# A change to a kernel

A Trainium2 kernel in raw Bass. Each change is traced through the code before it is run; then its result is given, and at the end why.

## The inputs

From the reference program:

~~~python
D_MODEL = 1024
BATCH = 1
SEQ = 256
DEPTH = 2
GRID_W = 64
CTX_LEN = 256
N_EVEN = (DEPTH + 1) // 2
N_ODD = DEPTH // 2
EPS = 1e-6
ROPE_HEAD_DIM = 64
ROPE_FREQS = ROPE_HEAD_DIM // 4
ROPE_BASE = 10000.0
SC_WIDTH = D_MODEL // 2
DA_HEADS = 4
DA_HEAD_DIM = ROPE_HEAD_DIM
DA_V_DIM = 2 * DA_HEAD_DIM
DA_QK_WIDTH = DA_HEADS * 2 * DA_HEAD_DIM
DA_WIDTH = DA_HEADS * DA_V_DIM
Q_BLOCK = 128
EVEN_SPLITS = (SC_WIDTH, 2 * SC_WIDTH, 3 * SC_WIDTH, 3 * SC_WIDTH + DA_QK_WIDTH, 3 * SC_WIDTH + 2 * DA_QK_WIDTH)
EVEN_IN = 3 * SC_WIDTH + 2 * DA_QK_WIDTH + DA_WIDTH
EVEN_OUT = SC_WIDTH + DA_WIDTH
POOL_WINDOWS = (2, 4, 8, 16)
POOL_RADII = tuple(w // 2 for w in POOL_WINDOWS)
POOL_GROUPS = 4
POOL_WIDTH = D_MODEL // 2
POOL_GROUP_DIM = POOL_WIDTH // POOL_GROUPS
RET_HEADS = 4
RET_QK_DIM = ROPE_HEAD_DIM
RET_V_DIM = 2 * RET_QK_DIM
RET_QK_WIDTH = RET_HEADS * RET_QK_DIM
RET_WIDTH = RET_HEADS * RET_V_DIM
RET_CHUNK = 128
ODD_OUT = POOL_WIDTH + RET_WIDTH
CHUNK = 64
def setup_inputs(seed=0):
    out = dict(first_inputs(seed))
    for name, value in second_inputs(seed + 1).items():
        if name != "x":
            out[name + "_2"] = value
    return out
def setup_inputs(seed=0):
    import zlib
    import numpy as np
    out = dict(_drawn_inputs(seed))
    spreads = {}
    factors = {'da_q_norm': 8.0,
     'da_k_norm': 8.0,
     'da_lq1': 8.0,
     'da_lk1': 8.0,
     'da_lq2': 8.0,
     'da_lk2': 8.0,
     'da_subln_g': 5.304,
     'pool_scale': 5.709,
     'ret_gn_g': 8.0,
     'ffn_conv_b': 8.0,
     'gdn_norm_w_2': 8.0,
     'hgrn_lb_logits_2': 8.0,
     'hgrn_norm_w_2': 8.0,
     'gla_w_gk2_2': 3.185,
     'gla_b_gk_2': 8.0,
     'gla_norm_w_2': 22.282}
    for name, (base, spread) in spreads.items():
        noise = np.random.default_rng([zlib.crc32(name.encode()), seed]).standard_normal(out[name].shape)
        drawn = base * np.exp(spread * noise) if base else spread * noise
        out[name] = __import__('jax').numpy.asarray(drawn.astype(out[name].dtype))
    for name, factor in factors.items():
        out[name] = (out[name] * factor).astype(out[name].dtype)
    return out
~~~

## The kernel

This version passes the check below. Parts that the changes do not touch are left out, as marked.

~~~python
from collections import deque
from contextlib import ExitStack
import numpy as np
import concourse.bass as bass
from concourse import mybir
P = 128
D = 1024
KT = D // P
F = 2816
FT = F // P
T = 256
CW = 2048
UW = 1024
NS = 8
SLACK = 1.0
SOON = 1
HELD = 5
EPS = 1e-6
LN_EPS = 1e-5
DN_ALPHA = 8.0 ** 0.25
# ... lines 21 to 60 left out
CORE = [("ident", 128), ("n1", 16), ("n2", 16), ("modb", 96), ("fcw", 132), ("fcb", 44), ("scw", 12),
# ... lines 62 to 68 left out
    at, out = 0, {}
# ... lines 70 to 76 left out
    def set(self, tok):
        self.tok = tok
class Bank(Ev):
    def set(self, bank, tok):
        self.bank, self.tok = bank, tok
# ... lines 82 to 95 left out
class Core:
    def __init__(self, nc, ctx):
# ... lines 98 to 101 left out
        self.by_name = {"s_" + e: s for e, s in self.sem.items()}
        self.n = {e: 0 for e in self.eng}
        self.seen = {e: {} for e in self.eng}
# ... lines 105 to 110 left out
        self.t = {e: 0.0 for e in self.eng}
        self.t["dma"] = 0.0
        self.clock = 0.0
        self.when = {}
        self.pump = lambda now, soon: None
        self.urgent = 0
    def flat(self, w):
        if w is None:
            return
        if isinstance(w, Ev):
            assert w.tok is not None
# ... lines 122 to 137 left out
        self.when[tok] = self.t[e] + 0.12
# ... lines 139 to 148 left out
    def v(self, f, *a, w=(), **kw):
        self.wait("v", w)
        self.t["v"] += 0.08 + self.size(a, kw) / 960
        return self.done("v", f(*a, **kw))
    def a(self, f, *a, w=(), **kw):
        self.wait("a", w)
        self.t["a"] += 0.15 + self.size(a, kw) / 1200
        return self.done("a", f(*a, **kw))
    def g(self, f, *a, w=(), **kw):
        self.wait("g", w)
        self.t["g"] += 0.3 + self.size(a, kw) / 470
        return self.done("g", f(*a, **kw))
    def mm(self, out, lhsT, rhs, start, stop, w=(), inc=False):
        self.wait("pe", w)
        n = self.size([out], {})
        self.t["pe"] += max(n, 256) / 2400 if rhs.dtype == F32R else max(n, 128) / 600
        ins = self.nc.tensor.matmul(out, lhsT, rhs, start=start, stop=stop)
        return self.done("pe", ins) if inc else None
    def tr(self, out, in_, ident, w=(), inc=False):
# ... lines 168 to 186 left out
        self.when[tok] = self.t["dma"] + 0.5
    def last(self):
        return [("s_" + e, self.n[e]) for e in ("pe", "v", "a", "g")]
    def fence(self, engines=("pe", "v", "a", "g")):
        now = self.last()
        for e in engines:
            self.wait(e, [t for t in now if t[0] != "s_" + e])
    def bank(self):
        while not self.banks.idle:
            self.force()
        b, toks = self.banks.take()
        self.wait("pe", toks)
        return b
    def close(self, b, toks):
        self.banks.give(b, toks)
    def spawn(self, gen, low=False, first=False):
        task = [gen, (), low]
        self.tasks.insert(0 if first else len(self.tasks), task)
        self.step(task)
    def step(self, task):
        try:
            task[1] = next(task[0])
        except StopIteration:
            self.tasks.remove(task)
    def ready(self, need):
        at, want = 0.0, {}
# ... lines 213 to 223 left out
    def unset(self, x):
        if isinstance(x, Ev):
            if x.tok is None:
# ... lines 227 to 232 left out
    def poll(self):
        again = True
        while again:
            again = False
            now = max(self.t["pe"], self.clock)
            if not self.urgent:
                self.pump(now, True)
            for task in sorted(self.tasks, key=lambda task: task[2]):
                at = self.ready(task[1])
                if at is not None and at <= now and not (task[2] and self.t["v"] > now + SLACK):
                    self.step(task)
                    again = True
                    break
        self.pump(max(self.t["pe"], self.clock), False)
    def force(self):
        best = None
        for task in sorted(self.tasks, key=lambda task: task[2]):
            at = self.ready(task[1])
            if at is not None:
                if task[2]:
                    at = max(at, self.t["v"]) + 1.2
                if best is None or at < best[0]:
                    best = (at, task)
        assert best is not None, "no task can go on"
# ... lines 257 to 263 left out
    def drain(self):
        while any(not task[2] for task in self.tasks):
            self.poll()
            if any(not task[2] for task in self.tasks):
                self.force()
class Scope:
# ... lines 270 to 275 left out
    def sb(self, name, shape, dt=F32):
        self.k.ntensor += 1
        return self.st.enter_context(self.k.nc.sbuf_tensor(f"{name}_{self.k.ntensor}", shape, dt))
    def both(self, name, shape):
        at = self.k.nc.sbuf_base
# ... lines 281 to 288 left out
class Stream:
    def __init__(self, k, W, plan):
        self.k, self.W, self.on_mod = k, W, {}
        at = k.nc.sbuf_base
# ... lines 293 to 295 left out
        self.items = []
        for j, (kind, key, i) in enumerate(plan):
            self.items += [(j, 0), (j, 1)] if kind == "w" else [(j, None)]
        self.plan = plan
        self.at = [n for n, (j, h) in enumerate(self.items) if h is not None]
        self.keys = [plan[self.items[n][0]][1] for n in self.at]
        self.loaded = 0
        self.freed = {}
        self.issued = Evs()
        self.made = self.taken = 0
        self.tok = {}
        self.load()
        k.pump = self.ahead
    def landed(self, n):
        return (self.sems[n % NS], 16 * (n // NS + 1))
    def load(self):
        k = self.k
        while self.loaded < len(self.items) and (self.loaded < NS or self.loaded - NS in self.freed):
            n = self.loaded
            j, h = self.items[n]
            k.wait("sp", self.freed.get(n - NS))
            slot = self.raw[:, n % NS]
            if h is None:
# ... lines 319 to 321 left out
            k.nc.sync.dma_start(dst, src).then_inc(k.by_name[self.sems[n % NS]], 16)
            k.moved(dst, self.landed(n), k.t["sp"])
            self.loaded += 1
            self.issued[n].set(())
            if h is None:
                k.spawn(self.other(n), True)
    def other(self, n):
        yield [self.landed(n)]
        kind, layer, i = self.plan[self.items[n][0]]
        slot = self.raw[:, n % NS].rearrange("p h c -> p (h c)")
        self.freed[n] = yield from self.on_mod[kind](layer, i, slot, self.landed(n))
        self.load()
    def pump(self, upto, now=None):
        k, nc = self.k, self.k.nc
        while self.made < len(self.at) and self.made <= upto:
            n = self.at[self.made]
# ... lines 338 to 340 left out
            if now is not None and (k.when[landed] > now or (self.made > self.taken + SOON and k.t["v"] > now + SLACK)):
# ... lines 342 to 346 left out
            self.tok[self.made] = [ta, tv]
            self.made += 1
# ... lines 349 to 357 left out
    def ahead(self, now, soon):
        if self.k.urgent:
            self.pump(self.made if self.k.t["v"] < now - 0.3 else self.taken, now)
        else:
            self.pump(self.taken + SOON if soon else len(self.at), now)
# ... lines 363 to 368 left out
def as3(k, out, xh, xl, wh, wl, first, last, w=(), inc=False):
    k.mm(out, xh, wh, first, False, w=w)
    k.mm(out, xh, wl, False, False)
    return k.mm(out, xl, wh, False, last, inc=inc)
def ws3(k, out, wh, wl, xh, xl, first, last, w=(), inc=False):
    k.mm(out, wh, xh, first, False, w=w)
    k.mm(out, wh, xl, False, False)
    return k.mm(out, wl, xh, False, last, inc=inc)
# ... lines 377 to 414 left out
def down(k, st, key, nk, x, xtok, evac, ready=None):
    bs = [[k.bank(), k.bank()] for _ in range(2)]
    us = {}
    def part(kt, tile, hf, inc):
        wh, wl, wt = st.parts(us[kt])
        k.until(xtok(kt, tile))
        xh, xl = x(kt, tile)
# ... lines 422 to 431 left out
        for hf in range(2):
# ... lines 433 to 449 left out
def fused_block(nc, W, x_in, ctx_in, core_in, b1_in, l1_in, c2_in, ln_in, mexp_in, out, stop=99):
    with ExitStack() as ctx:
        k = Core(nc, ctx)
        V, A, G = nc.vector, nc.scalar, nc.gpsimd
        CO, ncore = offsets(CORE)
        core = ctx.enter_context(nc.sbuf_tensor("core", [P, ncore], F32))
        xt = ctx.enter_context(nc.sbuf_tensor("xt", [P, 4, D], F32))
        half = ctx.enter_context(nc.sbuf_tensor("half", [P, 16], F32))
# ... lines 458 to 469 left out
        def finish(xt, toks):
            k.until(toks)
            k.wait("sp", [k.dma("sp", out[i], xt[:, i], w=toks) for i in range(2)])
# ... lines 473 to 478 left out
        def settle():
            k.drain()
            now = k.last()[1:]
            k.fence(("v", "a", "g"))
            return now
        def urgent(evs):
            def settled():
                yield evs
                k.urgent -= 1
            k.urgent += 1
            k.spawn(settled())
# ... lines 490 to 512 left out
        def up_first(key, H, htok, tiles, raw):
# ... lines 514 to 522 left out
            def turn(f):
# ... lines 524 to 527 left out
                for i in range(per):
                    for tile in sorted(tiles):
                        c = i * ntok + tile * P
                        t = k.tr(k.ps[b][:, c:c + P], raw[:, tile, (f + i) * P:(f + i + 1) * P], ident, w=need,
# ... lines 532 to 540 left out
        def ffn_up(s, key, H, htok, hh, hl, place, layer):
# ... lines 542 to 544 left out
            def act(f, first, second):
                yield [first, slots]
                i, old = slots.take()
                ab, sg = tmp[:, i, 0], tmp[:, i, 1]
                ps = k.ps[first.bank][:, first.at:first.at + T]
                if layer is None:
                    ts = k.a(A.activation, sg, ps, ACT.Silu, w=[first, old, first.share])
                    part_done(first, ts)
                else:
                    w_ = [C("fcw", layer * 66 + tap * 22 + f, 1) for tap in range(3)]
                    ta = k.a(A.activation, ab, ps, ACT.Identity, bias=C("fcb", layer * 22 + f, 1), scale=w_[1],
                             w=[first, old, first.share])
# ... lines 557 to 562 left out
                    part_done(first, tv)
                    yield [tv]
                    ts = k.a(A.activation, sg, ab, ACT.Silu, w=[tv])
                yield [ts, second]
                b, t = second.bank, second.tok
                tv = k.v(V.tensor_tensor, ab, sg, k.ps[b][:, 0:T], op=ALU.mult, w=[ts, t, old])
# ... lines 569 to 583 left out
        with Scope(k, fenced=True) as s1:
            at_s1 = nc.sbuf_base
            BO, nb1 = offsets(B1)
# ... lines 587 to 595 stand in the diff
            def B(name, i=0, n=None):
                at, size = BO[name]
                return b1[:, at + i:at + (i + n if n else size)]
            d_x, d_b1 = Evs(), Ev()
# ... lines 600 to 603 left out
            k.spawn(arrivals((), [(d_x[2 + i], xt[:, 2 + i], ctx_in[i]) for i in range(2)]))
            k.spawn(arrivals([st.issued[11]], [(d_x[i], xt[:, i], x_in[i]) for i in range(2)] + [(d_b1, b1[:, :], b1_in)]))
            t_half = k.v(V.memset, half[:, :], -0.5)
# ... lines 607 to 626 left out
            def by_rows(layer, i, raw, landed):
                for r in range(2):
                    col = 2 * i + r
                    part = col // 8
                    for who in range(2):
                        yield [t_silu[who]]
                        if part < need[layer][who]:
                            t = k.v(V.tensor_tensor_reduce, out=junk[:, len(t_junk) % 2], in0=raw[:, r * D:(r + 1) * D],
                                    in1=silu_c[:, who], scale=1.0, scalar=0.0, op0=ALU.mult, op1=ALU.add,
                                    accum_out=mod[:, layer, who, col:col + 1], w=[landed, t_silu[who], t_junk[-2:-1]])
# ... lines 637 to 641 left out
            def by_columns(layer, i, raw, landed):
                g, first = i // 2, i % 2 == 0
                if first:
# ... lines 645 to 647 left out
                for kt in range(4):
                    t = k.mm(k.ps[mrow[g].bank][0:2, :], ccol[:, :, i % 2 * 4 + kt], raw[:, kt * 512:(kt + 1) * 512],
                             first and kt == 0, not first and kt == 3, w=[landed, t_scol], inc=kt == 3)
                if not first:
                    k.spawn(turned(g, t))
                return t
            def turned(g, t):
# ... lines 655 to 659 left out
                for j in range(4):
                    tt = k.tr(k.ps[b][:, 2 * j:2 * j + 2], mrows[:, g, j * P:(j + 1) * P], ident[0:2, 0:2], w=[ta, d_core],
# ... lines 662 to 666 left out
                t_mod["half", g].set(tv)
            t_mod[0, 1].set([t_mod["half", 0], t_mod["half", 1]])
# ... lines 669 to 678 left out
            def norm_mod(layer, first, norm, tiles, xtok):
                n = stats[0]
                stats[0] += 1
                tA, tS = Evs(), Evs()
                h = {t: Halves([Ev(), Ev()]) for t in tiles}
                def columns():
                    yield [t_mod[layer, first], t_mod[layer, first + 1]]
                    for who in sorted({t // 2 for t in tiles}, reverse=True):
# ... lines 687 to 702 stand in the diff
                    wm = [tA[who], tS[who]]
                    yield [tx, d_core, k.banks, k.banks]
                    b0, b1 = k.bank(), k.bank()
                    t0 = flips(b0, [xh[:, j] for j in range(4)], [tx, d_core])
                    t1 = flips(b1, [xh[:, j] for j in range(4, 8)], ())
                    yield [t0, wm]
                    for j in range(4):
                        tv = k.v(V.tensor_scalar, y[:, j], k.ps[b0][:, j * P:(j + 1) * P],
                                 sc[:, j:j + 1], sh[:, j:j + 1], ALU.mult, ALU.add, w=[t0, wm])
                    k.close(b0, [tv])
                    for j in range(4, 8):
                        ta = k.a(A.activation, y[:, j], k.ps[b1][:, (j - 4) * P:(j - 3) * P],
                                 ACT.Identity, bias=sh[:, j:j + 1], scale=sc[:, j:j + 1], w=[t1, wm])
                    k.close(b1, [ta])
                    for hf, tk in enumerate((tv, ta)):
                        yield [tk]
                        rows_ = slice(hf * 4, hf * 4 + 4)
                        h[t][hf].set(split(k, y[:, rows_], Hh[:, rows_, cols], Hl[:, rows_, cols], [tk]))
                k.spawn(columns())
                for t in tiles:
                    k.spawn(tile_(t))
                return h
            def gate_tiles(layer, part, whos, old):
                toks = Evs()
                def rows_(who):
# ... lines 728 to 730 left out
                    last = []
                    for hf in range(2):
# ... lines 733 to 741 left out
                        last.append(ta)
                    toks[who].set(last)
# ... lines 744 to 746 left out
            def add_gated():
                slots = Slots(2)
                evs = Evs()
                def add(tile, hf, b, t, tg):
# ... lines 751 to 757 left out
                    tx = k.v(V.tensor_tensor, xt[:, tile, cols], xt[:, tile, cols], gtmp[:, i], op=ALU.add, w=[tv])
                    slots.give(i, [tx])
                    evs[tile, hf].set(tx)
# ... lines 761 to 763 left out
            def rotated(x8, z8, s8, tn):
                tz = []
                for hf in range(2):
                    for r in range(2):
                        tz.append(k.v(V.tensor_tensor, z8[:, :, r, hf], x8[:, :, r, 1 - hf],
                                      s8[:, r, hf].unsqueeze(1).to_broadcast([P, 8, 16]), op=ALU.mult, w=tn))
                return tz
            quarters = lambda a: a.rearrange("p (h r y f) -> p h r y f", h=8, r=2, y=2)
            with Scope(k, fenced=True) as s:
                kT = s.sb("kT", [P, 4, 512])
# ... lines 774 to 780 stand in the diff
                prod = s.sb("prod", [P, 2, 64])
                raw, rot = (grows[:, i].rearrange("p (t c) -> p t c", t=2) for i in range(2))
# ... lines 783 to 787 left out
                ub = s.sb("ub", [P, 2, 258])
                cg = s.sb("cg", [P, 2, 256])
                E_ = Evs()
                def tables():
# ... lines 792 to 803 left out
                    for i in range(2):
                        tl = k.v(V.tensor_tensor_reduce, out=prod[:, i], in0=B(("lq1", "lq2")[i]),
                                 in1=B(("lk1", "lk2")[i]), scale=1.0, scalar=0.0, op0=ALU.mult, op1=ALU.add,
                                 accum_out=lamt[:, i:i + 1], w=[d_b1])
# ... lines 808 to 810 left out
                    te = k.a(A.activation, lamt[:, 2:4], lamt[:, 0:2], ACT.Exp, w=[tl])
                    yield [te]
                    t1 = k.v(V.tensor_tensor, lamt[:, 4:5], lamt[:, 3:4], lamt[:, 2:3], op=ALU.subtract, w=[te])
# ... lines 814 to 817 left out
                def head_norm(which, tile, b, t):
                    yield [t, qs]
                    i, old = qs.take()
                    ta = k.a(A.activation, zz[:, i], k.ps[b][:, :], ACT.Square, w=[t, old])
                    tr = k.a(A.copy, raw[:, i], k.ps[b][:, :], w=[old])
                    k.close(b, [tr])
                    yield [ta]
                    tv = k.v(V.tensor_reduce, sst[:, i, 0], e8(zz[:, i]), axis=AX, op=ALU.add, w=[ta, old])
                    tg = k.g(G.tensor_scalar, sst[:, i, 1], sst[:, i, 0], 1.0 / 64, EPS, ALU.mult, ALU.add, w=[tv])
                    tg = k.g(G.tensor_tensor, sst[:, i, 2], sst[:, i, 1], half[:, 0:8], op=ALU.pow, w=[tg])
                    yield [tg, tr]
                    r8, o8 = e8(raw[:, i]), e8(rot[:, i])
                    tn = k.v(V.tensor_tensor, r8, r8, sst[:, i, 2].unsqueeze(2).to_broadcast([P, 8, 64]),
                             op=ALU.mult, w=[tg, tr])
                    yield [tn, E_["tab", which]]
                    if tile < 2:
                        s8 = tab[:, which, 1, tile].rearrange("p (r y f) -> p r y f", r=2, y=2)
                        tz = rotated(quarters(raw[:, i]), quarters(zz[:, i]), s8, [tn, E_["tab", which], tv])
# ... lines 836 to 838 left out
                        to = k.v(V.tensor_tensor, rot[:, i], rot[:, i], zz[:, i], op=ALU.add, w=[to, tz])
# ... lines 840 to 849 left out
                    if which:
                        te = k.a(A.copy, kT[:, :, cols], bank4(b), w=[tt])
                    else:
                        t0 = k.a(A.copy, qT[0:64, 0, :, cols], bank4(b)[0:64], w=[tt, E_["z"]])
                        te = k.a(A.copy, qT[64:128, 1, :, cols], bank4(b)[64:128])
# ... lines 855 to 864 left out
                def head(tile, h, ob, prev):
# ... lines 866 to 873 left out
                    for m in range(2):
                        tp.append(k.mm(k.ps[bs[m]][:, 0:nk], qT[:, m, h, tile * P:(tile + 1) * P],
# ... lines 876 to 884 left out
                    for m in range(2):
                        tp[m] = k.a(A.activation, pr[:, i, m, 0:nk], k.ps[bs[m]][:, 0:nk], ACT.Exp,
                                    bias=sm[:, i, 2 + m:3 + m], scale=0.125, accum_out=sm[:, i, 4 + m:5 + m],
# ... lines 888 to 913 left out
                def attention(tile):
                    E_["ob", tile] = Bank()
                    yield [E_["q", tile], k.banks, E_["last", tile]]
# ... lines 917 to 922 left out
                    E_["last", {2: 3, 3: 0, 0: 1, 1: None}[tile]].set(())
# ... lines 924 to 926 left out
                    ta = k.a(A.activation, osq, k.ps[ob][:, :], ACT.Square, w=[to, old])
# ... lines 928 to 930 left out
                    tg = k.g(G.tensor_scalar, ost[:, tile, 4:8], ost[:, tile, 0:4], 1.0 / P, EPS, ALU.mult, ALU.add,
                             w=[tv])
                    tg = k.g(G.tensor_tensor, ost[:, tile, 8:12], ost[:, tile, 4:8], half[:, 0:4], op=ALU.pow, w=[tg])
# ... lines 934 to 943 left out
                    yield [tt]
                    cols = slice(tile * P, (tile + 1) * P)
                    E_["y", tile].set(k.a(A.copy, qT[:, 0, :, cols], bank4(b), w=[tt]))
                    k.close(b, [E_["y", tile]])
                cs = Slots(1)
                t_u0 = k.g(G.memset, ub[:, :, :], 0.0)
                seqs = lambda a: a.rearrange("p (s c) -> p s c", s=2)
                def conv_tile(i, bc, tc, bx, bb):
                    yield [tc, cs]
                    j, old = cs.take()
                    tc = k.a(A.copy, cg[:, :, :], seqs(k.ps[bc][:, :]), w=[tc, old])
                    k.close(bc, [tc])
                    yield [tc, bx]
                    tu = k.v(V.tensor_tensor, ub[:, :, 1:257], cg[:, :, :], seqs(k.ps[bx.bank][:, :]), op=ALU.mult,
                             w=[bx, tc, t_u0, old])
                    k.close(bx.bank, [tu])
                    yield [tu]
                    tv = k.v(V.tensor_scalar, cg[:, :, :], ub[:, :, 0:256], C("scw", i, 1), None, ALU.mult,
                             w=[tu, d_core])
                    for tap in (1, 2):
                        yield [tv]
                        tv = k.v(V.scalar_tensor_tensor, cg[:, :, :], ub[:, :, tap:tap + 256],
                                 C("scw", tap * 4 + i, 1), cg[:, :, :], ALU.mult, ALU.add, w=[tv])
                    yield [tv, bb]
                    tv = k.v(V.tensor_tensor, yc[:, i], cg[:, :, :].rearrange("p s c -> p (s c)"),
                             k.ps[bb.bank][:, :], op=ALU.mult, w=[tv, bb])
                    k.close(bb.bank, [tv])
                    cs.give(j, [tv])
                    E_["yc", i].set(tv)
                E_["z"].set(k.g(G.memset, qT[:, :], 0.0))
                k.spawn(tables())
                spawn_qk = lambda which: lambda tile, b, t: k.spawn(head_norm(which, tile, b, t))
                as_group(k, st, "ev_qkv", H, t_h, order, evac=spawn_qk(1))
                as_group(k, st, "ev_qkv", H, t_h, order, evac=spawn_qk(0))
                E_["last", 2].set(())
                for tile in order:
                    k.spawn(attention(tile))
                as_group(k, st, "ev_qkv", H, t_h, order, evac=evac_v)
# ... lines 982 to 989 left out
                def cat(src, rows_, need, ev):
                    for tile in order:
# ... lines 992 to 997 left out
                k.spawn(cat(qT[:, 0], slice(4, 8), lambda tile: [E_["y", tile]], t_att))
                tg = gate_tiles(0, 2, (0, 1), [E_[n, t] for n in "qk" for t in order])
                start, t_x = add_gated()
                t_cat = {t: Halves([t_conv[t], t_att[t]]) for t in order}
                go = start(tg)
                evac = lambda hf: lambda tile, b, t: go(tile, hf, b, t)
# ... lines 1004 to 1010 stand in the diff
            with Scope(k, fenced=True) as s:
                hid = s.sb("hid", [P, FT, 512])
# ... lines 1013 to 1016 left out
                def act(f, first, second):
                    yield [first, slots]
# ... lines 1019 to 1021 left out
                    b, t = first.bank, first.tok
# ... lines 1023 to 1031 left out
                    ts = k.a(A.activation, sg, ab, ACT.Silu, w=[tv])
                    yield [ts, second]
                    tv = k.v(V.tensor_tensor, hid[:, f], sg, k.ps[second.bank][:, :], op=ALU.mult, w=[ts, second])
# ... lines 1035 to 1037 left out
                firsts = up_first("up0", H, t_h, order, hid[:, 10:14])
                ht = [t_h[t] for t in order]
# ... lines 1040 to 1044 left out
                old = [t_x[t] for t in order]
# ... lines 1046 to 1057 left out
                def part(hf, kt, tile, inc):
                    n = hf * FT + kt
                    if kt % 2 == 0 and tile == order[0]:
# ... lines 1061 to 1068 left out
                    if tile == order[-1]:
# ... lines 1070 to 1073 left out
                for hf in range(2):
                    bs = {t: k.bank() for t in order}
                    held = KT if hf else 0
                    for kt in range(FT - held):
                        for tile in order:
                            part(hf, kt, tile, tile == order[-1])
# ... lines 1080 to 1092 left out
            with Scope(k, fenced=True) as s:
# ... lines 1094 to 1112 left out
                qTp = s.sb("qTp", [P, 4, T])
# ... lines 1114 to 1116 left out
                S = s.sb("S", [P, 4, P])
# ... lines 1118 to 1157 left out
                def evac_qk(tile, b, t):
# ... lines 1159 to 1171 left out
                    tr = k.a(A.copy, rawq[:, tile], k.ps[b][:, :], w=[t])
# ... lines 1173 to 1175 left out
                    tz = rotated(quarters(rawq[:, tile]), quarters(zq[:, tile]), s8, [tr])
# ... lines 1177 to 1235 left out
                def scores(h, obs):
# ... lines 1237 to 1239 left out
                    for j in range(2):
                        tt = k.mm(k.ps[b][:, j * T:(j + 1) * T], kTp[:, h // 2, j * P:(j + 1) * P], qTp[:, h], True,
# ... lines 1242 to 1256 left out
                def outputs(tile, obs):
# ... lines 1258 to 1262 left out
                    ta = k.a(A.activation, yr[:, tile], k.ps[ob][:, :], ACT.Square, w=[to, E_["qdT", 0], E_["qdT", 1]])
# ... lines 1264 to 1266 left out
                    tg = k.g(G.tensor_scalar, ost[:, tile, 4:8], ost[:, tile, 0:4], 1.0 / P, EPS, ALU.mult, ALU.add,
                             w=[tv])
                    tg = k.g(G.tensor_tensor, ost[:, tile, 8:12], ost[:, tile, 4:8], half[:, 0:4], op=ALU.pow,
# ... lines 1270 to 1283 left out
                def pooling(g):
# ... lines 1285 to 1301 left out
                        tv = k.v(V.tensor_scalar, cat[:, g + r], k.ps[b][:, r * T:(r + 1) * T], C("psc", g + r, 1),
                                 None, ALU.mult, w=[tt, [E_["o", i, h] for i in range(2) for h in range(4)]])
# ... lines 1304 to 1310 stand in the diff
                as_group(k, st, "od_in", H, t_h, order, evac=lambda *a: k.spawn(evac_v(*a)))
                obs = [Bank(), Bank()]
# ... lines 1313 to 1318 left out
                t_pe = k.last()[0]
# ... lines 1320 to 1329 left out
                tg = gate_tiles(1, 2, (0,), [E_["S"], [E_[n, t] for n in ("T", "qdT") for t in range(2)]])
                start, t_x = add_gated()
                after = []
                def ready():
                    settle()
                    after.append(norm_mod(1, 3, "n2", [0, 1], t_x))
                    urgent([after[0][t] for t in range(2)])
# ... lines 1337 to 1341 left out
            if stop == 3:
                return finish(xt, [t_x[t] for t in range(2)])
            with Scope(k, fenced=True) as s:
# ... lines 1345 to 1349 left out
                first, d_c2 = Evs(), Ev()
                c2 = nc.alloc_sbuf_tensor_at("c2", [P, offsets(C2)[1]], F32, offset=at_s1)
                def ready():
                    d_c2.set(k.dma("sp", c2[:, :], c2_in, w=settle()))
                    for tile in range(2):
                        for hf in range(2):
                            k.spawn(to_H(xt, tile, hf, [t_x[tile][hf]], first), first=True)
                    urgent([first[tile, hf] for tile in range(2) for hf in range(2)])
# ... lines 1358 to 1360 left out
            if stop == 4:
                return finish(xt, [t_x[t] for t in range(2)])
        with Scope(k) as s2:
# ... lines 1364 to 1368 left out
            stat = s2.sb("lnstat", [P, 2, 16])
            lng, lnb = xt[:, 2], xt[:, 3]
            HF = [slice(0, 512), slice(512, 1024)]
# ... lines 1372 to 1379 left out
            def spawn(f):
                return lambda *a: k.spawn(f(*a))
# ... lines 1382 to 1394 left out
            def down_ln(key, nk, x, xtok, d_ln, x_old):
                ht, done = Evs(), Evs()
                banks = {(tile, hf): Bank() for tile in range(2) for hf in range(2)}
                def norm(tile):
                    xr = [xt[:, tile, c] for c in HF]
                    tb = []
                    for hf in range(2):
                        bk = banks[tile, hf]
                        yield [bk]
                        tx = k.v(V.scalar_tensor_tensor, xr[hf], xr[hf], DN_ALPHA, k.ps[bk.bank][:, :], ALU.mult, ALU.add,
# ... lines 1405 to 1411 left out
                    te = k.v(V.tensor_scalar, stat[:, tile, 14:15], stat[:, tile, 13:14], LN_EPS, None, ALU.add, w=[ta])
# ... lines 1413 to 1458 left out
            def gates_(s, gate, norm, dv, after):
                ev = Evs()
                def f(hf):
                    def g(tile, b, t):
                        g_ = gate[:, tile, HF[hf]]
                        yield [t]
                        tr = k.a(A.copy, g_, k.ps[b][:, :], w=[t])
                        k.close(b, [tr])
                        yield [tr, after]
                        ta = k.a(A.activation, g_, g_, ACT.Silu, w=[tr])
                        yield [ta]
                        g4 = g_.rearrange("p (h d) -> p h d", d=dv)
                        ev[tile, hf].set(k.v(V.tensor_tensor, g4, g4, norm.unsqueeze(1).to_broadcast([P, 512 // dv, dv]),
                                             op=ALU.mult, w=[ta]))
                    return spawn(g)
                return f, ev
            def small_proj(s, name, i, htok):
# ... lines 1476 to 1478 left out
                ts = split(k, w, wh[:, :], wl[:, :], [d_c2])
# ... lines 1480 to 1487 left out
            def bounds():
# ... lines 1489 to 1494 left out
                ts = []
# ... lines 1496 to 1514 left out
            def gdn(j, t_h, d_ln, x_old):
                with Scope(k, fenced=True) as s:
# ... lines 1517 to 1522 left out
                    X, Y = (s.sb(n, [P, 2, 8, P]) for n in "XY")
# ... lines 1524 to 1626 left out
                    def conv_g(which, h, b, t, dst):
# ... lines 1628 to 1632 left out
                        tx = [k.a(A.activation, tap3[:, i, n - 1, n:T], ps[:, 0:T - n], ACT.Identity, scale=w_[3 - n], w=[old])
# ... lines 1634 to 1655 left out
                    def inverse(c, q):
                        kh = lambda h: kf[:, q * 4 + h, c * P:(c + 1) * P]
                        r_ = lambda r: sm[:, r, c, q * 4:q * 4 + 4]
# ... lines 1659 to 1673 left out
                        tr = k.g(G.tensor_tensor, r_(8), r_(7), cst[:, 1, 0:4], op=ALU.pow, w=[t1, t_cst])
# ... lines 1675 to 1827 left out
                    def second(q):
# ... lines 1829 to 1831 left out
                        need = [E_["EG", q], E_["AT", 1, q], E_["q2", 1, q]]
# ... lines 1833 to 1852 left out
                    def outputs(c, q):
                        need = [E_["AT", c, q], E_["Z", c, q]]
# ... lines 1855 to 1869 left out
                    gates, t_gate = gates_(s, gate, Q("gnw", j * P, P), P, exps)
                    as_group(k, st, f"gdn{j}_z0", H, t_h, [0, 1], evac=gates(0))
                    k.spawn(decays(*small_proj(s, "wba", j, htok)))
                    for q in range(2):
                        if j == 0:
                            tz = k.g(G.memset, X[:, q], 0.0, w=k.last()[:1])
                            zeroed[q] = [k.dma("a", whole_way(xy_way[q, n]), X[:, q], w=[tz]) for n in range(2)]
                        k.spawn(diagonals(q))
                    for c, q in CQ:
                        k.spawn(inverse(c, q))
                    convolved(1, f"gdn{j}_k", [kf[:, 0:4], kf[:, 4:8]])
# ... lines 1881 to 1896 left out
                    E_["proj"].set(k.last()[0])
                    return down_ln(f"gdn{j}_out", KT, x_H, lambda kt, tile: hn[tile, kt // 4], d_ln, x_old)
            def decayed(s, nh, g, t_g, qf, kf, vt, t_qk, t_v, gate, t_gate, hn, proj, E, old):
                dv = D // nh
                per = 512 // dv
                mexp = s.sb("mexp", [P, 12 * P], F32R)
                AT = s.sb("AT", [P, 2, 4, P])
                AX1 = gtmp[:, 0].rearrange("p (i h t) -> p i h t", i=2, h=2)
                sq = s.sb("osq", [P, 512], BF16)
# ... lines 1906 to 1910 left out
                d_m = k.dma("sp", stage, mexp_in, w=k.last())
# ... lines 1912 to 1930 left out
                def level(gr, lv, merged):
# ... lines 1932 to 1948 left out
                    for hh in range(2):
                        for tile in range(2):
                            c = slice(tile * P, (tile + 1) * P)
                            if lv < 7:
                                l_ = r_ = E[:, i, sl, hh, c]
                            else:
                                l_, r_ = kf[:, gr * 2 + hh, c], qf[:, gr * 2 + hh, c]
                            n = hh * 2 + tile
                            tt = k.mm(k.ps[b][:, n * P:(n + 1) * P], l_, r_, True, True, w=tq, inc=n == 3)
                    yield [tt, E_["AT0", gr]]
                    mask = masks[:, 6 - lv] if lv < 7 else ident
                    ta = k.v(V.copy_predicated, AT[:, i], mask.bitcast(U32).unsqueeze(1).to_broadcast([P, 4, P]),
                             bank4(b), w=[tt, E_["AT0", gr], merged[-1:]])
# ... lines 1962 to 1964 left out
                    if len(merged) == 8:
                        E_["AT", gr].set(ta)
                def across(gr):
# ... lines 1968 to 1971 left out
                    tx = [k.v(V.tensor_tensor, E[:, i, 4, :, 0:P], E[:, i, 4, :, 0:P], kf[:, hs, 0:P], op=ALU.mult,
# ... lines 1973 to 1975 left out
                    yield [tx, k.banks]
                    b = k.bank()
                    for hh in range(2):
                        tt = k.mm(k.ps[b][:, hh * P:(hh + 1) * P], E[:, i, 4, hh, 0:P], E[:, i, 4, hh, P:T], True, True,
                                  w=tx, inc=hh == 1)
                    yield [tt, E_["av", gr - 2]]
                    tc = k.a(A.copy, AX1[:, i], k.ps[b][:, 0:256].rearrange("p (n c) -> p n c", c=P),
                             w=[tt, E_["av", gr - 2]])
                    k.close(b, [tc])
                    E_["AX", gr].set(tc)
                    grams = [E_["gram", gr, lv] for lv in range(8)]
                    yield [grams]
                    E_["free", gr].set([tt, grams])
                def cleared(gr):
                    yield [E_["av", gr - 2]]
                    E_["AT0", gr].set(k.g(G.memset, AT[:, gr % 2], 0.0, w=[E_["av", gr - 2]]))
                ob = {}
                def weighed(gr):
                    i = gr % 2
                    hf = gr * 2 // per
                    need = [E_["AT", gr], E_["AX", gr], t_v[0, hf], t_v[1, hf], E_["av", gr - 1]]
                    first = gr * 2 % per == 0
                    yield [need] + [k.banks] * (2 if first else 0)
                    if first:
                        for tile in range(2):
                            ob[tile, hf] = k.bank()
                    for tile in range(2):
                        for hh in range(2):
# ... lines 2004 to 2007 left out
                            tt = k.mm(o, AT[:, i, hh * 2 + tile], vt[:, tile, vs], True, tile == 0, w=need,
# ... lines 2009 to 2011 left out
                        if (gr * 2 + 2) % per == 0:
# ... lines 2013 to 2015 left out
                            k.spawn(norm_out(bk, tile, hf, per, (None, ()), gate, ost[:, n], sq[:, :], t_gate[tile, hf],
                                             E_["sq", n - 1], E_["sq", n], hn, proj))
                    E_["av", gr].set(tt)
                E_["sq", -1].set(())
                for gr in (-2, -1):
                    E_["free", gr].set(())
                    E_["av", gr].set(())
# ... lines 2023 to 2048 left out
                    def g(tile, b, t):
                        yield [t]
                        ta = k.a(A.copy, vt[:, tile, HF[hf]], k.ps[b][:, :], w=[t])
                        k.close(b, [ta])
                        ev[tile, hf].set(ta)
                    return spawn(g)
                return f
            def hgrn(t_h, d_ln, x_old):
                with Scope(k, fenced=True) as s:
                    kf = Hh_f[:, :, T:2 * T]
                    qf = Hl_f[:, :, T:2 * T]
                    gh = s.sb("gh", [P, 2, D], F32R)
                    gl = s.sb("gl", [P, 2, D], F32R)
                    vt = s.sb("vt", [P, 2, D])
                    gate = grows
                    E = s.sb("E", [P, 2, 8, 2, T])
# ... lines 2065 to 2070 left out
                    def forget(q):
# ... lines 2072 to 2094 left out
                        for tile in range(2):
# ... lines 2096 to 2099 left out
                            ts = split(k, k.ps[b][:, :], gh[:, tile, HF[q]], gl[:, tile, HF[q]], [tt])
# ... lines 2101 to 2129 left out
            def gla(t_h, d_ln, x_old):
                with Scope(k, fenced=True) as s:
# ... lines 2132 to 2140 left out
                    E = s.sb("E", [P, 2, 8, 2, T])
                    E_, t_q, t_k, t_v, hn = Evs(), Evs(), Evs(), Evs(), Evs()
                    t_one = k.v(V.memset, gk[:, :], 1.0)
                    def low(b, t):
# ... lines 2145 to 2216 left out
def pack_weights(inp):
# ... lines 2218 to 2236 left out
        for hf in range(2):
# ... lines 2238 to 2246 left out
    for hf in range(2):
# ... lines 2248 to 2256 left out
    other = {"m": lambda key, i: mw[key, i], "n": lambda key, i: sc[i]}
# ... lines 2258 to 2286 left out
    two = (1.0 + (i == j)) * 0.125
# ... lines 2288 to 2293 left out
def kernel(**inputs):
# ... lines 2295 to 2300 left out
    df, db, two, band = retention_consts()
# ... lines 2302 to 2304 left out
    core = packed(CORE, {
        "ident": np.eye(P), "n1": feat(inp["norm1_g"]), "n2": feat(inp["norm2_g"]), "modb": feat(inp["mod_b"]),
        "fcw": feat(inp["ffn_conv_w"]), "fcb": feat(inp["ffn_conv_b"]), "scw": feat(inp["sc_conv_w"]),
        "psc": feat(inp["pool_scale"]), "cc": feat(np.stack([inp["c"].reshape(D), inp["c_ctx"]]))})
# ... lines 2309 to 2321 left out
    low = [to_middle(b) for b in (4, 2, 1)]
# ... lines 2323 to 2346 left out
~~~

## The check

Each version is built for the chip and then run in the instruction-level simulator with its race detector on. The run must end, and the outputs must be finite and agree with the reference within bounds. A version can fail by a data race, a semaphore race, a deadlock, NaN or inf, wrong values, a read of memory that it has not written, or a refusal by the build. The simulator fills memory that was never written with NaN and refuses most reads of bytes that still belong to an earlier tile.

## Change 1, to the kernel above

~~~diff
--- before.py
+++ after.py
@@ -587,9 +587,11 @@
             b1 = s1.sb("b1", [P, nb1])
             silu_c = s1.sb("silu_c", [P, 2, D])
             mod = s1.sb("mod", [P, 2, 2, 48])
-            stat = s1.sb("stat", [P, 4, 3, 4])
+            stat = s1.sb("stat", [P, 4, 4, 4])
             stats = [0]
             junk = s1.sb("junk", [P, 2, D], BF16)
+            sq = s1.sb("sq", [P, 512], BF16)
+            t_sq = []
             ccol = s1.sb("ccol", [P, 2, KT])
             mrows = s1.sb("mrows", [2, 2, 512])
             order = [2, 3, 0, 1]
@@ -687,16 +689,20 @@
                         tA[who].set(scale_part(layer, first + 1, who, norm))
                         tS[who].set(mod_part(layer, first, who))
                 def tile_(t):
-                    yield [xtok[t]]
                     cols = slice(t * P, (t + 1) * P)
                     xh, y = Hh_f[:, :, cols], Hl_f[:, :, cols]
                     x = xt[:, t].rearrange("p (j c) -> p j c", c=P)
                     r_ = lambda r: stat[:, n, r, t:t + 1]
-                    ts = k.a(A.activation, xh, x, ACT.Square, accum_out=r_(0), w=[xtok[t]])
-                    te = k.g(G.tensor_scalar, r_(1), r_(0), 1.0 / D, EPS, ALU.mult, ALU.add, w=[ts])
-                    tr = k.g(G.tensor_tensor, r_(2), r_(1), half[:, 0:1], op=ALU.pow, w=[te, t_half])
+                    for hf in range(2):
+                        yield [xtok[t][hf]]
+                        ts = k.a(A.activation, sq[:, :], xt[:, t, hf * 512:(hf + 1) * 512], ACT.Square,
+                                 accum_out=r_(2 * hf), w=[xtok[t][hf], t_sq])
+                        t_sq[:] = [ts]
+                        te = k.g(G.tensor_scalar, r_(1), r_(2 * hf), 1.0 / D, r_(1) if hf else EPS, ALU.mult, ALU.add,
+                                 w=[ts, te if hf else ()])
+                    tr = k.g(G.tensor_tensor, r_(3), r_(1), half[:, 0:1], op=ALU.pow, w=[te, t_half])
                     yield [tr]
-                    tx = k.v(V.tensor_scalar, xh, x, r_(2), None, ALU.mult, w=[tr])
+                    tx = k.v(V.tensor_scalar, xh, x, r_(3), None, ALU.mult, w=[tr])
                     who = t // 2
                     sc = mod[:, layer, who, (first + 1) * 8:(first + 2) * 8]
                     sh = mod[:, layer, who, first * 8:(first + 1) * 8]
@@ -774,7 +780,7 @@
                 qT = s.sb("qT", [P, 2, 4, 512])
                 vt = s.sb("vt", [P, 4, 512])
                 yc = s.sb("yc", [P, 4, 512])
-                t_h = norm_mod(0, 0, "n1", order, d_x)
+                t_h = norm_mod(0, 0, "n1", order, {t: [d_x[t], d_x[t]] for t in order})
                 tab = s.sb("tab", [P, 2, 2, 2, 64])
                 lamt = s.sb("lamt", [P, 8])
                 sub = s.sb("sub", [P, P])
@@ -1004,7 +1010,6 @@
                 as_group(k, st, "ev_out", H, t_cat, order, evac=evac(0))
                 settle()
                 t_h = norm_mod(0, 3, "n2", order, t_x)
-                urgent([t_h[t] for t in order])
                 as_group(k, st, "ev_out", H, t_cat, order, evac=evac(1))
             if stop == 1:
                 return finish(xt, [t_x[t] for t in order])
@@ -1304,7 +1309,7 @@
                     k.close(b, [tv])
                     E_["p", g].set(tv)
                 k.spawn(decays())
-                E_["z"].set([k.v(V.memset, qTp[64:128, 0:4:2], 0.0), k.v(V.memset, qTp[0:64, 1:4:2], 0.0)])
+                E_["z"].set([k.g(G.memset, qTp[64:128, 0:4:2], 0.0), k.g(G.memset, qTp[0:64, 1:4:2], 0.0)])
                 ctx_cols = {0: (0, 512), 1: (0, 512), 2: (256, 512), 3: (256, 512)}
                 as_group(k, st, "od_in", H, t_h, order, cols=ctx_cols, evac=lambda *a: k.spawn(evac_qk(*a)))
                 k.spawn(states())
~~~

### Trace

1. Hunks in order.
- Hunk 1: `stat` grows from `[P, 4, 3, 4]` to `[P, 4, 4, 4]`; new SBUF tensor `sq` `[P, 512]` BF16 and list `t_sq`.
- Hunk 2: `tile_` squares in two halves into `sq` instead of `xh`; sums go to `r_(0)` and `r_(2)`; two GpSimd `tensor_scalar` build `r_(1)`; rstd moves to `r_(3)`. The opening `yield [xtok[t]]` goes.
- Hunk 3: the first `norm_mod` gets `{t: [d_x[t], d_x[t]]}`.
- Hunk 4: `urgent([t_h[t] for t in order])` is removed.
- Hunk 5: two `qTp` memsets move from VectorE to GpSimd.

2. Space. `stat` grows by 4·1·4·4 = 64 bytes and `sq` adds 512·2 = 1024 bytes per partition, 1088 in all. Some of the other allocations are left out, so no total can be formed. Both sit before `ccol` and `mrows` in `s1`, and `c2`, placed at `offset=at_s1`, is filled by its DMA only after `w=settle()`, at the end of that scope.

3. Indices and arithmetic. With n from `stats[0]` below 4 and rows 0 to 3, `stat[:, n, r, t:t + 1]` stays in `[P, 4, 4, 4]`. Trip hf=0: `accum_out=r_(0)` = S0 over columns 0..511; `r_(1) = S0/1024 + EPS`. Trip hf=1: `accum_out=r_(2)` = S1 over columns 512..1023; `r_(1) = S1/1024 + r_(1)`. The total is (S0+S1)/1024 + EPS, the old value. `r_(3) = r_(1) ** -0.5`, and `tx` reads `r_(3)`. Every row is written before it is read.

4. Legality of the second `te`. Operands: out `r_(1)`, in `r_(2)`, immediate `1.0 / D`, pointer scalar `r_(1)`, all fp32 `[P, 1]` in SBUF, none in PSUM. Is an immediate mixed with a pointer, the pointer being the output, allowed on GpSimd? The Trainium skill does not say. One element per partition is read and then written, on the same partition. A refusal stays possible but no printed line points to one.

5. Order on `r_(1)`. The Trainium skill, page GPSIMD Engine Reference, warns that consecutive Pool instructions are no barrier between cores. The second `te` carries `w=[ts, te if hf else ()]`, so it waits on the first `te`; `te` is local to the generator and survives the `yield`. `tr` waits on `[te, t_half]`. Whether `k.wait` emits waits on the engine's own semaphore is in lines left out; the same-engine `w=[tg]` chains in `head_norm` are written as waits in the same way.

6. The shared `sq`. ScalarE alone writes it; nothing reads it. First call: `t_sq` is empty, no earlier writer. Each later call has `w=[..., t_sq]`, and `t_sq[:] = [ts]` follows with no `yield` between, so every write waits on the latest earlier one, across tiles and across all `norm_mod` calls. Write-after-write is closed by `t_sq`.

7. `xtok[t][hf]`. First call: `[d_x[t], d_x[t]]`, both halves wait on the DMA of the whole tile. Later calls pass `t_x`; the unchanged line `[t_x[tile][hf]]` in the last `ready()` indexes the result of `add_gated` this way, and `evs[tile, hf].set(tx)` is set by the add on `xt[:, tile, cols]`. The shape of `t_x` at line 1086 is left out. `tx` reads all of `x`: `tr` follows the second `te`, which follows both `ts`, each of which waited on its half. The read of `xt` is ordered by that chain.

8. Waits lost with the old `ts`. The first write to `xh = Hh_f[:, :, cols]` was a ScalarE write behind `xtok[t]`; it is now the VectorE write `tx`, behind both halves by step 7. Can it overtake the matmuls of `ev_out` that read `H`? `tx` follows `evs[t, 1]`, which follows the evacuation of bank hf=1 of tile t, which follows the last matmul of that tile in the second `as_group`. The Trainium skill, page PSUM — Partial Sum Buffer, states that matmuls start and complete in program order, so earlier reads of `H` columns of tile t are finished. `settle()` before `norm_mod` fences `("v", "a", "g")` against each other, which covers earlier engine writes of `Hh` for VectorE as it did for ScalarE. At the first call `Hh_f` has no printed earlier writer; at line 1086 the preceding waits are left out.

9. Early start of hf=0. After `settle()` the hf=0 adds are drained, so `k.spawn(tile_(t))` may issue the first square while the second `as_group` runs. It reads `xt[:, t, 0:512]`; the concurrent add writes columns 512..1023. It writes `sq` and `r_(0)`, not `H`. Disjoint bytes. In `ready()` of layer 1 with tiles `[0, 1]` the bytes are disjoint in the same way, with `settle()` first.

10. Removed `urgent`. It raises `k.urgent`, which only chooses the arguments of `self.pump` in `poll` and `ahead`, and spawns `settled()`, which issues no instruction. No device wait goes with it. Without it the weight splits are issued further ahead on ScalarE and VectorE; their slot waits are inside `pump`, lines left out, and the mode is the default one used at every other stage. Build-time progress: `tile_` tasks remain non-low tasks that `drain` and `force` step. Waits name only tokens of instructions already issued (`assert w.tok is not None`), so a new issue order forms no cycle on the engines.

11. `qTp` memsets on GpSimd. `qTp = s.sb("qTp", [P, 4, T])` is fp32 SBUF. Ranges: partitions 64..127 of heads 0, 2 and partitions 0..63 of heads 1, 3, starting at 64 and 0; the two are disjoint, so no order is needed between them. `E_["z"]` holds both tokens. Do they overwrite bytes still in use by the previous scope? `qTp` belongs to a `Scope(k, fenced=True)` and `fence` defaults to `("pe", "v", "a", "g")`, GpSimd included; whether it runs there at all is in lines left out.

12. Readers of `qTp`. `k.mm(..., qTp[:, h], ...)` in `scores` reads all 128 partitions, zeros included. TensorE needed a cross-engine order after the VectorE memsets already. Was it given by `E_["z"]` or only by a later VectorE token? The `w=` lists of `evac_qk` and `scores` are left out. The tokens are stored in `E_["z"]`, which follows the engine change wherever it is waited on; in the even layer the printed `w=[tt, E_["z"]]` uses that name so. GpSimd neighbours are the `decays()` work before and the `ost` statistics after, on other tensors.

13. Weighing. Values are unchanged (step 3), `sq` is closed by `t_sq`, `r_(1)` by `te if hf else ()`, and `xh` by the chain through `xtok[t][1]`. No printed line shows a certain fault. The remaining possibilities, in order of meeting: a build refusal for space or for the GpSimd pointer scalar, then a race on `qTp`. The riskiest new access is the GpSimd write of `qTp` against the matmul in `scores`, closed by `E_["z"].set([...])` carrying both tokens. The forecast is a pass.

Verdict before the run: it passes the check (chance of passing: 77 in 100).

### Result

The version failed with a data race.

~~~text
RaceCondition: Serialization hazard (Pool instruction with Q7 core 4 writing SBUF partitions 64-79 then Pool instruction with Q7 core 0 writing SBUF partitions 64-79): the earlier instruction is Pool instruction #65 and engine Pool is only synchronized with Pool instructions through #64 when the current instruction issues; two Q7 cores both reading, or both writing, the same 16 SBUF partitions at the same time can corrupt data and hang the Pool engine (seen on trn2 hardware). Make the Pool engine wait for the earlier instruction's completion before it issues the current one.
Earlier instruction:
I-5544 :  PL TensorTensor wait:S[s_g]>=59 out=[dt.float32@stat_8_set+44:[[64, 128], [1, 1]]] in=[dt.float32@stat_8_set+36:[[64, 128], [1, 1]], dt.float32@half_set:[[16, 128], [1, 1]]] op=AluOpType.pow  update:S[s_g]++1
Current instruction:
I-5574 :  PL Memset out=[dt.float32@qTp_35_set+65536:[[1024, 64], [512, 2], [1, 256]]] mode=Const constant=0  update:S[s_g]++1
~~~

## Trying a fix

The earlier instruction is the `pow` of `tile_`: `stat` element 44 is n=2, row 3, tile 0, on 128 partitions, so Q7 core 4 writes partitions 64-79. The current one is the memset of `qTp[64:128, 0:4:2]`, moved from VectorE by hunk 5. Cores are counted from its start partition 64, so core 0 writes partitions 64-79. It has no wait, and Pool is synchronized only through #64, not #65. Step 11 compared the two memsets' bytes only. The repair must make Pool wait for all earlier Pool work before this memset, and for this memset before any later 128-partition Pool instruction, where the cores swap back. Chaining the second memset, which starts at 0, supplies the latter once for everything after it. The other printed GpSimd operands span all partitions.

~~~diff
--- before.py
+++ after.py
@@ -1310,5 +1310,6 @@
                     E_["p", g].set(tv)
                 k.spawn(decays())
-                E_["z"].set([k.g(G.memset, qTp[64:128, 0:4:2], 0.0), k.g(G.memset, qTp[0:64, 1:4:2], 0.0)])
+                t_qz = k.g(G.memset, qTp[64:128, 0:4:2], 0.0, w=k.last()[3:])
+                E_["z"].set([t_qz, k.g(G.memset, qTp[0:64, 1:4:2], 0.0, w=[t_qz])])
                 ctx_cols = {0: (0, 512), 1: (0, 512), 2: (256, 512), 3: (256, 512)}
                 as_group(k, st, "od_in", H, t_h, order, cols=ctx_cols, evac=lambda *a: k.spawn(evac_qk(*a)))
~~~

`k.last()[3:]` is the newest `s_g` token, so #65 and everything before it complete before the shifted memset. The second memset waits for `t_qz`, and Pool issues in order, so no later Pool instruction meets the shifted cores unfinished. Both waits name issued instructions, so no cycle forms. No space is added. What remains is a fault hidden so far: a reader of `qTp` that does not wait on `E_["z"]`, or one due to the removed `urgent`. A pass is likely. Chance of passing: 84 in 100.

The patched version passed the check.

The pass bears out that both waits, on the newest `s_g` token and on `t_qz`, close this hazard; the patched version was not run on a chip. It cures the fault and keeps the memsets on GpSimd. It gives up the overlap of the first memset with earlier Pool work and of the second with the first. No run tested either wait alone. The lines by which `k.wait` emits a wait on the engine's own semaphore are left out, but the message shows such a wait: the Pool instruction I-5544 carries `wait:S[s_g]>=59`. Of the tries, "compared the two memsets' bytes only" is false: step 11 also weighed `fence` and the previous scope.

## Why change 1 failed

The deciding rule comes from the message: two different Q7 cores must not both read or both write the same 16 partitions unordered, even in different tensors. The Trainium skill, page GPSIMD Engine Reference, agrees that consecutive Pool instructions are no barrier. Before the change these memsets ran on VectorE, which has no Q7 cores. On trn2, such an overlap has been seen to corrupt data and hang the engine, as the message says; whether the two cores meet depends on timing, and this version was not run on a chip.

The trace in hindsight. Step 12 went wrong: "GpSimd neighbours are the `decays()` work before and the `ost` statistics after, on other tensors." It assumed that Pool instructions on different tensors need no order. It also named a neighbour from lines left out; the message names `tr` on `stat`.

Step 11 recorded ranges "starting at 64 and 0" but looked for an order only where bytes could be shared, between the two memsets and with the previous scope. It leaned on `fence` with "GpSimd included", although the printed `if t[0] != "s_" + e` never makes GpSimd wait on its own semaphore.

The printed code showed a memset without `w=`, the only printed GpSimd instruction starting at partition 64, behind 128-partition Pool writes. Step 5 cited the warning about Q7 cores and applied it only to `r_(1)`.

Step 13 ranked the wrong pair, the memset against `scores`. The refusals it feared for space and the pointer scalar did not occur, since the version built and ran, and the patched version passed with both in place. The counts in steps 2 and 3 hold. Step 10 was loose on `poll`: there `if not self.urgent:` decides whether the first `self.pump` call is made at all, rather than choosing its arguments, which has no bearing on this fault. Its claim that the mode without `urgent` is "the default one used at every other stage" is false as well: both printed `ready()` functions call `urgent`.

To carry over. When an instruction moves to GpSimd, count its Q7 cores from the start partition of its operand. Where it and an earlier or later Pool instruction have different cores both reading, or both writing, the same 16 partitions, check that Pool waits for the earlier one before it issues the later one, even on other tensors. A fence that skips the engine's own semaphore does not by itself give this order.
